# A change to a kernel

A Trainium2 kernel in raw Bass. Each change is traced through the code before it is run; then its result is given, and at the end why.

## The inputs

From the reference program:

~~~python
D_MODEL = 1024
BATCH = 1
SEQ = 512
DEPTH = 1
DEC_BATCH = 1
DEC_SEQ = 32
PAST_LEN = 1024
CHUNK = 64
Q_BLOCK = 128
EPS = 1e-6
GLA_HEADS = 4
GLA_DK = D_MODEL // 2 // GLA_HEADS
GLA_DV = D_MODEL // GLA_HEADS
GLA_RANK = 16
GLA_TAU = 16.0
GLA_CHUNK = 64
DIFF_HEADS = 8
DIFF_DH = D_MODEL // DIFF_HEADS // 2
DIFF_DV = 2 * DIFF_DH
N_GROUPS = 4
EXPERTS_PER_GROUP = 4
N_EXPERTS = N_GROUPS * EXPERTS_PER_GROUP
TOP_K = 2
D_EXPERT = 512
EXPERT_BLOCK = 128
GLA_QK = GLA_HEADS * GLA_DK
GLA_V = GLA_HEADS * GLA_DV
DIFF_QK = DIFF_HEADS * 2 * DIFF_DH
DIFF_V = DIFF_HEADS * DIFF_DV
IN_SIZES = (GLA_QK, GLA_QK, GLA_V, GLA_V, GLA_RANK, DIFF_QK, DIFF_QK, DIFF_V, D_MODEL, D_MODEL)
D_IN = sum(IN_SIZES)
kernel_name = "gla_diffattn_hmoe_streaming_step"
~~~

The reference program's inputs, by name, type and shape:

~~~text
x_prompt: float32 [1, 512, 1024]
x_sample: float32 [1, 32, 1024]
cache_k: float32 [1, 1, 1024, 8, 128]
cache_v: float32 [1, 1, 1024, 8, 128]
state_gla: float32 [1, 1, 4, 128, 256]
norm_mix: float32 [1, 1024]
w_in: float32 [1, 1024, 8208]
w_decay: float32 [1, 16, 512]
b_decay: float32 [1, 512]
gla_norm: float32 [1, 256]
w_proj_a: float32 [1, 1024, 1024]
lambda_q1: float32 [1, 64]
lambda_k1: float32 [1, 64]
lambda_q2: float32 [1, 64]
lambda_k2: float32 [1, 64]
diff_norm: float32 [1, 128]
w_proj_b: float32 [1, 1024, 1024]
w_out: float32 [1, 1024, 1024]
norm_ffn: float32 [1, 1024]
w_router_group: float32 [1, 1024, 4]
b_router_group: float32 [1, 4]
w_router_expert: float32 [1, 1024, 16]
b_router_expert: float32 [1, 16]
w_gate: float32 [1, 16, 1024, 512]
w_up: float32 [1, 16, 1024, 512]
w_down: float32 [1, 16, 512, 1024]
norm_final: float32 [1024]
~~~

## The kernel

This version passes the check below. Parts that the changes do not touch are left out, as marked.

~~~python
from contextlib import ExitStack
import concourse.bass as bass
from concourse import mybir
ALU = mybir.AluOpType
ACT = mybir.ActivationFunctionType
F32 = mybir.dt.float32
F16 = mybir.dt.float16
I32 = mybir.dt.int32
AX_X = mybir.AxisListType.X
P = 128
D = 1024
KC = D // P
TP = 512
TS = 32
NT = TP + TS
TILES = [(i * P, P) for i in range(TP // P)] + [(TP, TS)]
NTILE = len(TILES)
HALF = NT // 2
PAST = 1024
VBUF = 3
EPS = 1e-6
CHUNK = 64
GH, DK, DV = 4, 128, 256
RANK = 16
TAU = 16.0
NCH = TP // CHUNK + 1
DH, DVB = 8, 128
DQ = 64
LAM_INIT = 0.2
NG, EG = 4, 4
NE = NG * EG
FE = 512
CAP = 128
MORE = (NT - 1) // CAP
NOVF = 2 * NT // CAP
NBLK = NE + NOVF
PARTS, PART, PBUF = 6, KC * FE // 2, 3
BIG = 1e30
WC = 256
RING = 2
F32R = mybir.dt.float32r
C_QA, C_KA, C_VA, C_RA, C_CODE = 0, 512, 1024, 2048, 3072
# ... lines 43 to 69 left out
def build(nc, x_prompt, x_sample, cache_k, cache_v, state_gla, norm_mix, w_in, w_decay, b_decay, gla_norm, w_proj_a,
# ... lines 71 to 78 left out
    units_of = {}
    for u, d in enumerate(units):
        units_of.setdefault(d["kind"], []).append(u)
    h2_rows = nc.dram_tensor("h2_rows", (NT, D), F32)
    y_rows = nc.dram_tensor("y_rows", (NBLK * CAP, D), F32)
    h2_rows, y_rows = h2_rows.ap(), y_rows.ap()
    ctx = ExitStack()
    with ctx:
        def sem(name):
            return ctx.enter_context(nc.semaphore(name))
# ... lines 89 to 97 left out
        g_mix, g_gla, g_diff, b_dec = small[:, 0:8], small[:, 8:16], small[:, 16:17], small[:, 17:21]
        g_diff_s = small[:, 21:22]
        lamt = sb("lamt", [P, 4, DQ])
        lam = sb("lam", [P, 8])
        stat = sb("stat", [P, 64])
        wr = sb("wr", [P, KC, NG + NE])
        br = sb("br", [P, NG + NE])
        w_code = sb("w_code", [P, KC, RANK])
        w_dec = sb("w_dec", [RANK, GH * DK])
# ... lines 107 to 118 left out
        S = sb("S", [P, 2, GH, DV], stack=low)
        S_in = sb("S_in", [P, GH, DV], stack=low)
        kend = sb("kend", [P, NTILE, GH, DK], stack=low)
        att = sb("att", [P, GH, CHUNK], stack=low)
# ... lines 123 to 142 left out
        x0 = sb("x0", [P, NTILE, D], stack=xa)
# ... lines 144 to 148 left out
        wc_hi = sb("wc_hi", [P, KC, P], F32R, stack=gla)
        wc_lo = sb("wc_lo", [P, KC, P], F32R, stack=gla)
# ... lines 151 to 153 left out
        vb = sb("vb", [P, NTILE, DH * DVB], stack=dif)
        kb_rows = sb("kb_rows", [P, 2, D], stack=dif)
        dist = sb("dist", [P, TP], stack=dif)
        bias = sb("bias", [P, 2, TP + TS // 2], stack=dif)
# ... lines 158 to 160 left out
        att_st = sb("att_st", [P, 2, 8], stack=dif)
# ... lines 162 to 169 left out
        dist_s = sb("dist_s", [P, PAST + TS], stack=smp)
# ... lines 171 to 198 left out
        rt = sb("rt", [P, 12, NTILE * NE], stack=ex)
        rs = sb("rs", [P, 16, NTILE], stack=ex)
# ... lines 201 to 221 left out
        def rep(ap, axis, n):
            a = ap.unsqueeze(axis)
            shape = list(a.shape)
            shape[axis] = n
            return a.broadcast_to(shape)
# ... lines 227 to 229 left out
        bias_s = bias[:].rearrange("p a n -> p (a n)")
        scs = sc[:].rearrange("p k a n -> p k (a n)")
        pTs_v = kb_rows[:].rearrange("p a n -> p (a n)")[:, 0:(PAST // P + 1) * P].rearrange("p (c q) -> p c q", q=P)
# ... lines 233 to 239 stand in the diff
        s_dve = sem("s_dve")
        s_act = sem("s_act")
        s_lamp, s_lame = sem("s_lamp"), sem("s_lame")
        s_xsq, s_xrs = sem("s_xsq"), sem("s_xrs")
        s_h = sem("s_h")
        s_hx = sem("s_hx")
        s_hT = sem("s_hT")
        s_w = [sem(f"s_w{i}") for i in range(RING)]
        s_hi, s_lo = sem("s_hi"), sem("s_lo")
        s_wc_hi, s_wc = sem("s_wc_hi"), sem("s_wc")
# ... lines 250 to 252 left out
        s_ev = {"A": sem("s_evA"), "D": sem("s_evD")}
# ... lines 254 to 260 left out
        s_dS, s_S, s_o = sem("s_dS"), sem("s_S"), sem("s_o")
        s_osq, s_og = sem("s_osq"), sem("s_og")
# ... lines 263 to 269 stand in the diff
        s_scm, s_tt, s_exp = sem("s_scm"), sem("s_tt"), sem("s_exp")
        s_pr, s_px, s_pT, s_pvq = sem("s_pr"), sem("s_px"), sem("s_pT"), sem("s_pvq")
# ... lines 272 to 283 left out
        s_gd, s_ge, s_ed, s_ee = sem("s_gd"), sem("s_ge"), sem("s_ed"), sem("s_ee")
# ... lines 285 to 296 left out
        s_zero = sem("s_zero")
# ... lines 298 to 301 left out
        def hook(u, *what):
            hooks.setdefault(u, []).append(what)
        hook(units_of["ka"][-1], "code")
        for f in range(GH + 2):
            hook(units_of["va"][2 * f], "dec", f)
        for i in range(NTILE):
            hook(units_of["ra"][6 + i], "kend", i)
# ... lines 309 to 314 stand in the diff
            hook(last_wo[i], "h2", i)
            hook(last_wo[min(i + 1, NTILE - 1)], "router", i)
        first_qb, last_unit = units_of["qb"][0], len(units) - 1
        last_pa = units_of["pa"][-1]
        def kind_of(u):
            return units[u]["kind"]
        def tile_ring(n):
            return ring[:, n % RING]
# ... lines 323 to 327 left out
        def part_of(r, j):
            if not isinstance(r, int):
                return r * PARTS + (j - 2), (j + 1) % PBUF, j, r * 16 + (16 if j < 4 else 0)
            seq = j if r == 0 else PARTS * r - 2 + j - (4 if r == NE else 0) if r <= NE else PARTS * (r - 1) + j
            loads = r + (1 if j < 4 else 0) if r <= NE else r
            return seq, seq % PBUF, j, 16 * loads
        def third_after(r, j):
            if isinstance(r, int) and r == 0:
                return part_of(0, 3) if j == 0 else part_of(1, j - 1)
            if j < 3:
                return part_of(r, j + 3)
            if isinstance(r, int) and r == NE - 1:
                return part_of(NE, 4 + j - 3) if j < 5 else None
            return part_of(r + 1, j - 3)
        def emptied(eng, u):
            eng.wait_ge(s_ev[units[u]["eng"]], units[u]["count"])
        block = ctx.enter_context(nc.Block())
# ... lines 345 to 351 stand in the diff
                sp.dma_start(ring[:, n % RING, :].rearrange("p (c n) -> p c n", c=KC), src).then_inc(s_w[n % RING], 16)
            sp.wait_ge(s_unit, last_unit + 1)
            def load_part(e, j):
                w, n = ((w_gate, FE), (w_up, FE), (w_down, D))[j // 2]
                c = PART // n
                src = w[0, bass.ds(e, 1)].rearrange("a (c p) n -> p (a c) n", p=P)[:, c * (j % 2):c * (j % 2) + c]
                sp.dma_start(raw[:, j].rearrange("p (c n) -> p c n", c=c), src).then_inc(s_raw[j], 16)
            for j in range(PARTS):
                load_part(0, j)
            for j in range(4):
                sp.wait_ge(s_elo, part_of(0, j)[0] + 1)
                load_part(1, j)
            with sp.Fori(2, NE) as r:
                for j in range(PARTS):
                    before = part_of(r - 1, j)[0]
                    sp.wait_ge(s_elo, before + 1)
                    load_part(r if j < 4 else r - 1, j)
            for j in (4, 5):
                sp.wait_ge(s_elo, part_of(NE - 1, j)[0] + 1)
                load_part(NE - 1, j)
            sp.wait_ge(s_ovi, 1)
            n_ovf = sp.value_load(ovi[0:1, 0:1], min_val=0, max_val=NOVF)
            for i in range(NOVF):
                e = sp.value_load(ovi[0:1, 1 + i:2 + i], min_val=0, max_val=NE - 1)
                with sp.If(n_ovf > i):
                    sp.wait_ge(s_elo, PARTS * (NE + i))
                    for j in range(PARTS):
                        load_part(e, j)
            for i, (t0, n) in enumerate(TILES):
                sp.wait_ge(s_fo, i + 1)
                dst = y_prompt[0, t0:t0 + n] if i < NTILE - 1 else y_sample[0]
                sp.dma_start(dst, fo[0:n, i]).then_inc(s_out[i % 2], 16)
            sp.wait_ge(s_out[0], 48)
            sp.wait_ge(s_out[1], 32)
            for i in range(2):
                sp.wait_ge(s_kst[i], 16 * ((NTILE + 1 - i) // 2))
                sp.wait_ge(s_h2st[i], 16 * ((NTILE + 1 - i) // 2))
            sp.wait_ge(s_vst, 32)
            sp.wait_ge(s_Sst, 32)
        @block.gpsimd
        def _(pool):
            steps = [0]
            def step(ins):
                steps[0] += 1
                ins.then_inc(s_pool, 1)
                pool.wait_ge(s_pool, steps[0])
            step(pool.memset(ident[:], 0.0))
            step(pool.affine_select(out=ident[:], in_=ident[:], compare_op=ALU.not_equal, fill=1.0, base=0,
                                    pattern=[[-1, P]], channel_multiplier=1))
            step(pool.memset(ones[:], 1.0))
# ... lines 402 to 411 stand in the diff
                step(pool.affine_select(out=t, in_=t, compare_op=ALU.is_ge, fill=0.0, base=0,
                                        pattern=[[1, CHUNK]], channel_multiplier=-1))
            pool.tensor_copy(trimask[:], trif[:]).then_inc(s_const, 1)
# ... lines 415 to 420 stand in the diff
            pool.dma_start(new_s_p[0, 0].rearrange("h k v -> k h v"), S[:, 0]).then_inc(s_Sst, 16)
            pool.wait_ge(s_S, NCH)
# ... lines 423 to 426 left out
            step(pool.iota(dist[:], pattern=[[-1, TP]], base=TP - P, channel_multiplier=1,
                           allow_small_or_imprecise_dtypes=True))
# ... lines 429 to 435 stand in the diff
                pool.dma_start(dst.rearrange("t h d -> t (h d)"), kb_rows[0:n, i % 2]).then_inc(s_kst[i % 2], 16)
            emptied(pool, units_of["vb"][-1])
# ... lines 438 to 448 stand in the diff
                    pool.wait_ge(s_hpv, h - VBUF + 1)
# ... lines 450 to 460 stand in the diff
            pool.wait_ge(s_obT, DH + 2)
            for i in range(2):
                pool.wait_ge(s_kst[i], 16 * ((NTILE + 1 - i) // 2))
            pool.wait_ge(s_vst, 32)
            for i, (t0, n) in enumerate(TILES):
                src = x_prompt[0, t0:t0 + n] if i < NTILE - 1 else x_sample[0]
                pool.dma_start(x2[0:n, i], src).then_inc(s_x2[i], 16)
            pool.dma_start(gffn[:], norm_ffn.broadcast_to([P, D])).then_inc(s_g, 16)
            pool.dma_start(gfin[:], norm_final.unsqueeze(0).broadcast_to([P, D])).then_inc(s_g, 16)
# ... lines 470 to 479 left out
            def rows_in(i):
                n = TILES[i][1]
                pool.wait_ge(s_h2, i + 1)
                pool.dma_start(h2_rows[TILES[i][0]:TILES[i][0] + n], h2[0:n, i % 2]).then_inc(s_h2st[i % 2], 16)
# ... lines 484 to 487 left out
            for j in range(2):
                seq, buf, slot, _ = part_of(0, j)
                pool.wait_ge(s_ehi, seq + 1)
                pool.tensor_tensor(e_lo[:, buf], raw[:, slot], e_hi[:, buf].bitcast(F32), ALU.subtract).then_inc(s_elo, 1)
# ... lines 492 to 508 left out
            for i, (t0, n) in enumerate(TILES):
                for k in range(2):
                    pool.indirect_dma_start(yg[0:n, i, k], None, y_rows,
                                            bass.IndirectOffsetOnAxis(ysl[0:n, k, i:i + 1], 0)).then_inc(s_yg[i], 16)
        @block.scalar
        def _(act):
            steps = [0]
            def step(ins):
                steps[0] += 1
                ins.then_inc(s_act, 1)
                act.wait_ge(s_act, steps[0])
# ... lines 520 to 548 stand in the diff
                    act.wait_ge(s_unit, stage_units[n - 2][-1] + 1)
                act.activation(w_hi[:, n % 2], tile_ring(n), ACT.Copy).then_inc(s_hi, 1)
            def output_apart(hi, src):
                for c in range(0, KC, 2):
                    act.activation(hi[:, c:c + 2], src[:, c:c + 2], ACT.Copy).then_inc(s_ohi, 1)
            def do(what, i=0):
                if what == "code":
                    act.wait_ge(s_code_mm, 1)
                    act.activation(code[:].rearrange("r (b t) -> r b t", b=2), ps[0:RANK, 4:6, 0:HALF], ACT.Copy).then_inc(s_code, 1)
                elif what == "dec":
                    if i < GH:
                        act.wait_ge(s_dec_mm, i + 1)
                        act.activation(t1[:, i].rearrange("p (b t) -> p b t", b=2), ps[:, 4 + 2 * (i % 2):6 + 2 * (i % 2), 0:HALF],
                                       ACT.Abs, bias=b_dec[:, i:i + 1]).then_inc(s_abs, 1)
                        act.wait_ge(s_abs, i + 1)
                        step(act.activation(t1[:, i], t1[:, i], ACT.Exp, scale=-1.0))
                        act.activation(t1[:, i], t1[:, i], ACT.Ln, bias=ones[:, 0:1]).then_inc(s_ln, 1)
                    if 1 <= i <= GH:
# ... lines 567 to 573 left out
                        act.activation(ebl[:, f, 8:9], bT[:, f, NT - 1:NT], ACT.Exp, scale=1.0 / TAU).then_inc(s_exps, 1)
                elif what == "kend":
                    n = TILES[i][1]
                    act.wait_ge(s_ke_mm, i + 1)
                    act.activation(kend[0:n, i].rearrange("p h d -> p (h d)"), ps[0:n, 4 + i % 4], ACT.Copy).then_inc(s_ke, 1)
                elif what == "gla":
# ... lines 580 to 586 left out
                    act.activation(stat[0:n, 20:24], stat[0:n, 16:20], ACT.Sqrt, bias=eps[0:n], scale=1.0 / DV).then_inc(s_osq, 1)
                elif what == "kout":
# ... lines 589 to 592 left out
                    for k in range(2):
                        act.activation(kb_rows[0:n, i % 2, 512 * k:512 * k + 512], ps[0:n, b + k], ACT.Copy).then_inc(s_krow, 1)
                elif what == "attn":
                    attention()
                    act.wait_ge(s_obT, DH + 2)
# ... lines 598 to 612 left out
            def attention():
# ... lines 614 to 618 left out
                def sample_roots(g):
                    act.wait_ge(s_hpv, 4 * (g + 1))
                    if g:
                        act.wait_ge(s_bx, DH + g)
                    act.activation(ob[0:TS], ps[0:TS, 0], ACT.Square).then_inc(s_sqr, 1)
                    act.wait_ge(s_brs, g + 1)
                    act.activation(stat[0:TS, 28:32], stat[0:TS, 24:28], ACT.Sqrt, bias=eps[0:TS], scale=1.0 / DVB).then_inc(s_bsq, 1)
                k = 0
                for h in range(DH):
                    for q in range(4):
                        w = P * (q + 1)
                        act.wait_ge(s_tt, 2 * k + 2)
                        act.activation(sc[:, k % 2, 0, 0:w], sc[:, k % 2, 0, 0:w], ACT.Exp, bias=att_st[:, k % 2, 0:1],
                                       scale=-1.0, accum_out=att_st[:, k % 2, 2:3])
                        act.activation(sc[:, k % 2, 1, 0:w], sc[:, k % 2, 1, 0:w], ACT.Exp, bias=att_st[:, k % 2, 1:2],
                                       scale=-1.0, accum_out=att_st[:, k % 2, 3:4]).then_inc(s_exp, 1)
# ... lines 635 to 641 left out
                act.wait_ge(s_row, DH)
                act.activation(head_st[:, 1], head_st[:, 0], ACT.Sqrt, bias=eps[:], scale=1.0 / DVB).then_inc(s_bsq, 1)
                for h in range(0, DH, 2):
                    act.wait_ge(s_bx, h + 1)
                    act.activation(qbT[:, h, 0:TP], ps[:, h], ACT.Copy, scale=g_diff_s).then_inc(s_obT, 1)
                for g in range(2):
                    for j in range(4):
                        h = 4 * g + j
                        for b in range(2):
# ... lines 651 to 653 left out
                            act.activation(kcT[:, h % 2, 512 * b:512 * b + 512], ps[:, 6 + b], ACT.Copy).then_inc(s_kcT, 1)
# ... lines 655 to 662 left out
                    for b in range(3):
# ... lines 664 to 668 left out
                        act.activation(pTs_v[0:rows, 4 * b:4 * b + nb].rearrange("p c q -> p (c q)"),
                                       ps[0:rows, 6 + b % 2, 0:nb * P], ACT.Copy).then_inc(s_spT, 1)
                    sample_roots(g)
            def probs_out(k):
                w = P * (k % 4 + 1)
                act.wait_ge(s_px, k + 1)
                if k >= 2:
                    act.wait_ge(s_pvq, k - 1)
# ... lines 677 to 682 stand in the diff
                        act.wait_ge(s_Sst, 32)
                    act.wait_ge(s_unit, u + 1)
                    kind, a, b, bank = d["kind"], d["a"], d["b"], bank_of[u]
                    if d["token_major"]:
                        dst, src = rows_of({"va": va, "ra": ra, "vb": vb}[kind], d, bank)
                        act.activation(dst, src, ACT.Silu if kind == "ra" else ACT.Copy).then_inc(s_ev["A"], 1)
                    else:
                        f = WC // P * d["nth"] + a
                        cols = slice(HALF * b, HALF * b + HALF)
                        dst = {"qa": fmA[:, f % 8, cols], "ka": fmA[:, (GH + f) % 8, cols], "ga": mixT[:, f, cols], "qb": qbT[:, f, cols],
# ... lines 693 to 695 left out
                        elif kind == "qb":
                            act.activation(dst, ps[:, bank, 0:HALF], ACT.Copy, scale=-DQ ** -0.5).then_inc(s_ev["A"], 1)
                        else:
                            act.activation(dst, ps[:, bank, 0:HALF], ACT.Copy).then_inc(s_ev["A"], 1)
                if kind_of(u) == "pb":
                    a, b = d["a"], d["b"]
                    f = WC // P * d["nth"] + a
                    act.wait_ge(s_sum, u - units_of["pb"][0] + 1)
                    act.activation(m_hi[:, f, HALF * b:HALF * b + HALF], tmpm[:, b], ACT.Copy).then_inc(s_mhi, 1)
                if d["last"] and d["tile"] + RING < len(wtiles):
# ... lines 706 to 721 stand in the diff
            def silu(e, up):
                act.wait_ge(s_part, up[0] + 1)
                after(act, s_hh, e)
                act.activation(sg[:], ps[:, 0], ACT.Silu).then_inc(s_sg, 1)
            def h_out(e):
                act.wait_ge(s_at, e + 1)
                act.activation(hh_hi[:].rearrange("p c t -> p (c t)"), ps[:, 2], ACT.Copy).then_inc(s_hhi, 1)
            def y_out(e, slot, down):
                act.wait_ge(s_part, down[0] + 1)
                act.activation(yo[:, slot], ps[:, 6:8].rearrange("p b n -> p (b n)"), ACT.Copy).then_inc(s_y, 1)
# ... lines 732 to 737 left out
            def body(r, odd, last=False):
                part_hi(third_after(r, 0))
                h_out(r - 1)
                part_hi(third_after(r, 1))
                if not last:
                    x_out(r + 1, 1 - odd)
                part_hi(third_after(r, 2))
                part_hi(third_after(r, 3))
                silu(r, part_of(r, 3))
                part_hi(third_after(r, 4))
# ... lines 748 to 755 stand in the diff
            for j in range(1, 4):
                part_hi(third_after(0, j))
            silu(0, part_of(0, 3))
# ... lines 759 to 767 left out
            act.wait_ge(s_zero, 16 * NOVF)
# ... lines 769 to 783 left out
            act.activation(stat[:, 60:61], eps[:], ACT.Sqrt).then_inc(s_exdone, 1)
            for i, (t0, n) in enumerate(TILES):
                act.wait_ge(s_f, 2 * (i + 1))
                step(act.activation(sqf[0:n], x2[0:n, i], ACT.Square, accum_out=stat[0:n, 50 + i:51 + i]))
                act.activation(stat[0:n, 55 + i:56 + i], stat[0:n, 50 + i:51 + i], ACT.Sqrt, bias=eps[0:n], scale=1.0 / D).then_inc(s_fsq, 1)
        @block.tensor
        def _(pe):
# ... lines 791 to 794 left out
            pe.wait_ge(s_const, 1)
            for i, (t0, n) in enumerate(TILES):
                pe.wait_ge(s_h, i + 1)
                if i >= 2:
                    pe.wait_ge(s_hT, i - 1)
                b = 4 + 2 * (i % 2)
                transposes(n, [(ps[:, b + c // 4, P * (c % 4):P * (c % 4) + n], x0[0:n, i, P * c:P * c + P]) for c in range(KC)], s_hx)
            pe.wait_ge(s_hT, NTILE)
# ... lines 803 to 806 left out
            def do(what, i=0):
                n = TILES[i][1] if i < NTILE else 0
                t0 = TILES[i][0] if i < NTILE else 0
                if what == "code":
                    pe.wait_ge(s_wc, 1)
# ... lines 812 to 1075 left out
            for i in range(NOVF):
                with pe.If(n_ovf > i):
# ... lines 1078 to 1085 left out
                    for j in range(PARTS - 2, PARTS):
                        Dn(part_of(e + 1, j))
        @block.vector
        def _(dve):
            steps = [0]
            def step(ins):
                steps[0] += 1
# ... lines 1093 to 1106 stand in the diff
                step(dve.tensor_tensor(h_hi[:, :, t0:t0 + n], src, rep(g_mix, 2, n), ALU.mult))
                for c in range(KC):
# ... lines 1109 to 1121 stand in the diff
            def output_apart(lo, src, hi, done):
                for c in range(0, KC, 2):
                    dve.wait_ge(s_ohi, done + c // 2 + 1)
                    dve.tensor_tensor(lo[:, c:c + 2], src[:, c:c + 2], hi[:, c:c + 2].bitcast(F32), ALU.subtract).then_inc(s_olo, 1)
            def do(what, i=0):
                n = TILES[i][1] if i < NTILE else 0
                t0 = TILES[i][0] if i < NTILE else 0
                if what == "dec":
                    if i < GH:
                        dve.wait_ge(s_abs, i + 1)
                        src = ps[:, 4 + 2 * (i % 2):6 + 2 * (i % 2), 0:HALF]
                        dve.tensor_scalar(bT[:, i].rearrange("p (b t) -> p b t", b=2), src, b_dec[:, i:i + 1], 0.0, ALU.add, ALU.min).then_inc(s_dec_rd, 1)
                    if 1 <= i <= GH:
# ... lines 1135 to 1142 left out
                        dve.tensor_scalar(t2[:, f, TP:NT], bT[:, f, TP:NT], bT[:, f, NT - 1:NT], -1.0, ALU.subtract, ALU.mult).then_inc(s_delta, 1)
# ... lines 1144 to 1152 left out
                elif what == "gla":
                    chunks = [2 * i, 2 * i + 1] if i < NTILE - 1 else [NCH - 1]
                    m = CHUNK if i < NTILE - 1 else TS
                    for c in chunks:
# ... lines 1157 to 1159 left out
                        dve.wait_ge(s_mz, 1)
                        dve.wait_ge(s_zero, 16 * NOVF)
                        if c >= 2:
                            dve.wait_ge(s_o, c - 1)
                        dve.copy_predicated(att[rows, :, 0:m], rep(trimask[rows, 0:m], 1, GH),
                                            ps[rows, 4, 0:GH * CHUNK].rearrange("p (h t) -> p h t", h=GH)[:, :, 0:m]).then_inc(s_att, 1)
# ... lines 1166 to 1180 left out
                    step(dve.reciprocal(stat[0:n, 32:36], stat[0:n, 20:24]))
                    if i == 0:
                        emptied(dve, units_of["ra"][-1])
                    for h in range(GH):
                        last = dve.scalar_tensor_tensor(ra[0:n, i, DV * h:DV * h + DV], ps[0:n, 5 + h // 2, DV * (h % 2):DV * (h % 2) + DV],
                                                        stat[0:n, 32 + h:33 + h], ra[0:n, i, DV * h:DV * h + DV], ALU.mult, ALU.mult)
                    last.then_inc(s_og, 1)
# ... lines 1188 to 1193 stand in the diff
                elif what == "oa":
                    output_apart(oa_lo, fmA, oa_hi, 0)
                elif what == "h2":
                    dve.wait_ge(s_2sq, i + 1)
                    step(dve.reciprocal(stat[0:n, 45 + i:46 + i], stat[0:n, 45 + i:46 + i]))
# ... lines 1199 to 1203 left out
                    dve.scalar_tensor_tensor(h2[0:n, i % 2], x2[0:n, i], stat[0:n, 45 + i:46 + i], gffn[0:n], ALU.mult, ALU.mult).then_inc(s_h2, 1)
                elif what == "router":
                    dve.wait_ge(s_lgm, i + 1)
                    if i == 0:
# ... lines 1208 to 1217 stand in the diff
                    dve.tensor_copy(vb[:, 0:4, DVB * h:DVB * h + DVB],
                                    ps[:, 2 + 5 * (h % 2)].rearrange("p (q d) -> p q d", q=4)).then_inc(s_row, 1)
                def head_normed(h):
                    rows = vb[:, 0:4, DVB * h:DVB * h + DVB]
                    dve.tensor_tensor(rows, rows, rep(head_st[:, 2, 4 * h:4 * h + 4], 2, DVB), ALU.mult).then_inc(s_bo, 1)
                def sample_normed(g):
                    dve.wait_ge(s_sqr, DH + g + 1)
                    dve.tensor_reduce(stat[0:TS, 24:28], ob[0:TS].rearrange("p (q d) -> p q d", q=4), AX_X, ALU.add).then_inc(s_brs, 1)
                    dve.wait_ge(s_bsq, g + 2)
                    step(dve.reciprocal(stat[0:TS, 36:40], stat[0:TS, 28:32]))
                    dve.tensor_tensor(ob[0:TS].rearrange("p (q d) -> p q d", q=4), ps[0:TS, 0].rearrange("p (q d) -> p q d", q=4),
                                      rep(stat[0:TS, 36:40], 2, DVB), ALU.mult).then_inc(s_bo, 1)
                def head_out(k, dst, src):
                    dve.wait_ge(s_bx, k + 1)
                    dve.tensor_scalar(dst, src, g_diff_s, None, ALU.mult).then_inc(s_obT, 1)
                def combine(k):
# ... lines 1234 to 1239 left out
                    dve.scalar_tensor_tensor(sc[:, k % 2, 0, 0:w], sc[:, k % 2, 0, 0:w], st[:, 4:5], sc[:, k % 2, 1, 0:w],
                                             ALU.mult, ALU.add).then_inc(s_pr, 1)
                dve.wait_ge(s_vst, 32)
                k = 0
                for h in range(DH):
                    dve.wait_ge(s_bias, h + 1)
                    for q in range(4):
# ... lines 1247 to 1250 left out
                        for a in range(2):
                            dve.tensor_tensor_reduce(sc[:, k % 2, a, 0:w], ps[:, b + a, 0:w], bias[:, h % 2, TP - w:TP], 1.0, 3.0e38,
                                                     ALU.add, ALU.min, att_st[:, k % 2, a:a + 1]).then_inc(s_tt, 1)
# ... lines 1254 to 1259 left out
                head_rows(DH - 1)
                dve.wait_ge(s_row, DH)
                dve.wait_ge(s_bsq, 1)
                step(dve.reciprocal(head_st[:, 2], head_st[:, 1]))
                for h in range(4):
                    head_normed(h)
                for h in range(1, DH, 2):
                    head_out(h, qbT[:, h, 0:TP], ps[:, h])
# ... lines 1268 to 1274 stand in the diff
                    if g:
                        dve.wait_ge(s_spx, 3 * g)
                    for a in range(2):
                        dve.tensor_tensor_reduce(scs[:, a], ps[:, 3 * a:3 * a + 3].rearrange("p b n -> p (b n)")[:, 0:PAST + TS],
                                                 bias_s, 1.0, 3.0e38, ALU.add, ALU.min, att_st[:, g, a:a + 1]).then_inc(s_stt, 1)
                    st = att_st[:, g]
                    dve.wait_ge(s_sexp, g + 1)
                    step(dve.reciprocal(st[:, 4:6], st[:, 2:4]))
                    step(dve.tensor_tensor(st[:, 5:6], st[:, 5:6], lam[:, 4:5], ALU.mult))
                    step(dve.tensor_scalar(scs[:, 1], scs[:, 1], st[:, 5:6], None, ALU.mult))
                    dve.scalar_tensor_tensor(scs[:, 0], scs[:, 0], st[:, 4:5], scs[:, 1], ALU.mult, ALU.add).then_inc(s_spr, 1)
                    sample_normed(g)
# ... lines 1287 to 1292 stand in the diff
                        dve.wait_ge(s_Sst, 32)
                    dve.wait_ge(s_unit, u + 1)
                    kind, a, b, bank = d["kind"], d["a"], d["b"], bank_of[u]
                    if kind == "wo":
# ... lines 1297 to 1300 left out
                        dve.tensor_tensor(dst, src, dst, ALU.add).then_inc(s_ev["D"], 1)
                    elif d["token_major"]:
                        dst, src = rows_of({"va": va, "ra": ra, "vb": vb}[kind], d, bank)
                        dve.tensor_copy(dst, src).then_inc(s_ev["D"], 1)
                    else:
# ... lines 1306 to 1308 left out
                        if kind == "pa":
                            emptied(dve, u_of("ga", d["nth"], a, b))
                            dve.tensor_tensor(mixT[:, f, cols], src, mixT[:, f, cols], ALU.mult).then_inc(s_ev["D"], 1)
                        elif kind == "pb":
# ... lines 1313 to 1315 left out
                            dve.tensor_tensor(tmpm[:, b], mixT[:, f, cols], tmpm[:, b], ALU.add).then_inc(s_sum, 1)
                            dve.wait_ge(s_mhi, k + 1)
                            dve.tensor_tensor(m_lo[:, f, cols], tmpm[:, b], m_hi[:, f, cols].bitcast(F32), ALU.subtract).then_inc(s_ev["D"], 1)
                        elif kind == "qb":
                            dve.tensor_scalar(qbT[:, f, cols], src, -DQ ** -0.5, None, ALU.mult).then_inc(s_ev["D"], 1)
                        else:
                            dst = {"qa": fmA[:, f % 8, cols], "ka": fmA[:, (GH + f) % 8, cols], "kb": kbT[:, f, cols]}[kind]
                            dve.tensor_copy(dst, src).then_inc(s_ev["D"], 1)
                if d["last"] and d["tile"] + RING < len(wtiles):
# ... lines 1325 to 1332 left out
            dve.tensor_tensor(t3d(0, NG), gl, rep(rs[:, 0], 2, NG), ALU.subtract).then_inc(s_gd, 1)
# ... lines 1334 to 1487 left out
~~~

## The check

Each version is built for the chip and then run in the instruction-level simulator with its race detector on. The run must end, and the outputs must be finite and agree with the reference within bounds. A version can fail by a data race, a semaphore race, a deadlock, NaN or inf, wrong values, a read of memory that it has not written, or a refusal by the build. The simulator fills memory that was never written with NaN and refuses most reads of bytes that still belong to an earlier tile.

## Change 1, to the kernel above

~~~diff
--- before.py
+++ after.py
@@ -233,7 +233,7 @@
         def u_of(kind, nth, a, b):
             return next(u for u, d in enumerate(units) if (d["kind"], d["nth"], d["a"], d["b"]) == (kind, nth, a, b))
         s_x = [sem(f"s_x{i}") for i in range(NTILE)]
-        s_small = sem("s_small")
+        s_gmix, s_small = sem("s_gmix"), sem("s_small")
         s_wcode = sem("s_wcode")
         s_const = sem("s_const")
         s_pool = sem("s_pool")
@@ -263,7 +263,7 @@
         s_ox, s_oaT = sem("s_ox"), sem("s_oaT")
         s_Sst = sem("s_Sst")
         s_mz = sem("s_mz")
-        s_dist = sem("s_dist")
+        s_dist, s_dist_s = sem("s_dist"), sem("s_dist_s")
         s_bs = sem("s_bs")
         s_bias = sem("s_bias")
         s_kx, s_krow, s_kst, s_vst = sem("s_kx"), sem("s_krow"), [sem("s_kst0"), sem("s_kst1")], sem("s_vst")
@@ -309,6 +309,7 @@
             hook(units_of["ga"][3 * i + 2], "gla", i)
             hook(units_of["vb"][2 * i + 1], "kout", i)
         hook(units_of["ga"][-1], "oa")
+        hook(units_of["vb"][-1], "dist")
         hook(units_of["gb"][-1], "attn")
         last_wo = [units_of["wo"][-len(TILES[::2]) + i // 2] for i in range(NTILE)]
         for i in range(NTILE):
@@ -345,7 +346,26 @@
         @block.sync
         def _(sp):
             dram = {"w_in": w_in, "w_proj_a": w_proj_a, "w_proj_b": w_proj_b, "w_out": w_out}
+            def small_loads():
+                with nc.allow_non_contiguous_dma("a few parameter columns"):
+                    for h in range(GH):
+                        sp.dma_start(g_gla[:, 2 * h:2 * h + 2], gla_norm[0].rearrange("(c p) -> p c", p=P)).then_inc(s_small, 16)
+                    sp.dma_start(g_diff, diff_norm[0].rearrange("(c p) -> p c", p=P)).then_inc(s_small, 16)
+                    sp.dma_start(b_dec, b_decay[0].rearrange("(c p) -> p c", p=P)).then_inc(s_small, 16)
+                    for k, l in enumerate((lambda_q1, lambda_k1, lambda_q2, lambda_k2)):
+                        sp.dma_start(lamt[:, k], l.broadcast_to([P, DQ])).then_inc(s_small, 16)
+                    sp.dma_start(w_code[:], w_in[0, :, C_CODE:C_CODE + RANK].rearrange("(c p) n -> p c n", p=P)).then_inc(s_wcode, 16)
+                    sp.dma_start(w_dec[:], w_decay[0]).then_inc(s_wcode, 16)
+                    sp.dma_start(wr[:, :, 0:NG], w_router_group[0].rearrange("(c p) n -> p c n", p=P)).then_inc(s_wcode, 16)
+                    sp.dma_start(wr[:, :, NG:NG + NE], w_router_expert[0].rearrange("(c p) n -> p c n", p=P)).then_inc(s_wcode, 16)
+                    sp.dma_start(br[:, 0:NG], b_router_group.broadcast_to([P, NG])).then_inc(s_wcode, 16)
+                    sp.dma_start(br[:, NG:NG + NE], b_router_expert.broadcast_to([P, NE])).then_inc(s_wcode, 16)
+            with nc.allow_non_contiguous_dma("a few parameter columns"):
+                sp.dma_start(g_mix, norm_mix[0].rearrange("(c p) -> p c", p=P)).then_inc(s_gmix, 16)
+            sp.wait_ge(s_x[2], 16)
             for n, (name, col) in enumerate(wtiles):
+                if n == RING:
+                    small_loads()
                 if n >= RING:
                     sp.wait_ge(s_lo, n - RING + 1)
                 src = dram[name][0, :, col:col + WC].rearrange("(c p) n -> p c n", p=P)
@@ -402,10 +422,6 @@
             step(pool.memset(wc_hi[:].bitcast(F32), 0.0))
             step(pool.memset(wc_lo[:].bitcast(F32), 0.0))
             step(pool.memset(eps[:], EPS))
-            pool.wait_ge(s_mz, 1)
-            for i in range(NOVF):
-                pool.dma_start(y_rows[CAP * (NE + i):CAP * (NE + i + 1)].rearrange("p (a n) -> p a n", n=256),
-                               rep(att[:].rearrange("p h t -> p (h t)"), 1, D // 256)).then_inc(s_zero, 16)
             step(pool.memset(trif[:], 1.0))
             for a in range(2):
                 t = trif[64 * a:64 * a + 64, :]
@@ -415,6 +431,11 @@
             step(pool.memset(keep[:], 1.0))
             step(pool.memset(keep[:, 0:TP].rearrange("p (c t) -> p c t", t=CHUNK)[:, :, 0:1], 0.0))
             pool.memset(keep[:, TP:TP + 1], 0.0).then_inc(s_const, 1)
+            pool.wait_ge(s_mz, 1)
+            pool.wait_ge(s_hT, NTILE)
+            for i in range(NOVF):
+                pool.dma_start(y_rows[CAP * (NE + i):CAP * (NE + i + 1)].rearrange("p (a n) -> p a n", n=256),
+                               rep(att[:].rearrange("p h t -> p (h t)"), 1, D // 256)).then_inc(s_zero, 16)
             pool.wait_ge(s_ke_mm, NTILE)
             pool.dma_start(S_in[:], state_gla[0, 0].rearrange("h k v -> k h v")).then_inc(s_sin, 16)
             pool.wait_ge(s_S, NCH - 1)
@@ -429,7 +450,7 @@
             for j in range(4):
                 for g in range(2):
                     step(pool.memset(slope[32 * j:32 * j + 32, g:g + 1], 2.0 ** -(4 * g + j + 1)))
-            step(pool.memset(att_st[:], 0.0))
+            pool.memset(att_st[:], 0.0).then_inc(s_dist, 1)
             for i, (t0, n) in enumerate(TILES):
                 pool.wait_ge(s_krow, 2 * (i + 1))
                 dst = new_k_p[0, 0, t0:t0 + n] if i < NTILE - 1 else new_k_s[0, 0]
@@ -438,11 +459,18 @@
             emptied(pool, units_of["vb"][-2])
             pool.dma_start(new_v_p[0, 0].rearrange("(i p) h d -> p i (h d)", p=P), vb[:, 0:4]).then_inc(s_vst, 16)
             pool.dma_start(new_v_s[0, 0].rearrange("t h d -> t (h d)"), vb[0:TS, 4]).then_inc(s_vst, 16)
+            def head_bias(h):
+                pool.tensor_scalar(bias[:, h % 2, 0:TP], dist[:], 2.0 ** -(h + 1), None, ALU.mult).then_inc(s_bias, 1)
+            pool.wait_ge(s_bs, 1)
+            head_bias(0)
+            head_bias(1)
+            pool.wait_ge(s_bias, 2)
             pool.wait_ge(s_unit, units_of["gb"][-1] + 1)
             for j in range(4):
                 last = pool.iota(dist_s[32 * j:32 * j + 32], pattern=[[-1, PAST + TS]], base=PAST,
                                  channel_multiplier=1, allow_small_or_imprecise_dtypes=True)
-            last.then_inc(s_dist, 1)
+            last.then_inc(s_dist_s, 1)
+            pool.wait_ge(s_dist_s, 1)
             def load_cache(h):
                 pool.dma_start(kraw[:, h % 2], cache_k[0, 0, :, h, :].rearrange("(c p) d -> p c d", p=P)).then_inc(s_kc[h % 2], 16)
                 if h >= VBUF:
@@ -450,11 +478,9 @@
                 pool.dma_start(vc[:, h % VBUF], cache_v[0, 0, :, h, :].rearrange("(c p) d -> p c d", p=P)).then_inc(s_vc[h % VBUF], 16)
             for h in range(2):
                 load_cache(h)
-            pool.wait_ge(s_bs, 1)
-            for h in range(DH):
-                if h >= 2:
-                    pool.wait_ge(s_tt, 8 * (h - 1))
-                pool.tensor_scalar(bias[:, h % 2, 0:TP], dist[:], 2.0 ** -(h + 1), None, ALU.mult).then_inc(s_bias, 1)
+            for h in range(2, DH):
+                pool.wait_ge(s_tt, 8 * (h - 1))
+                head_bias(h)
             for h in range(2, DH):
                 pool.wait_ge(s_kcx, 2 * (h - 1))
                 load_cache(h)
@@ -520,29 +546,18 @@
             for i, (t0, n) in enumerate(TILES):
                 src = x_prompt[0, t0:t0 + n] if i < NTILE - 1 else x_sample[0]
                 act.dma_start(x0[0:n, i], src).then_inc(s_x[i], 16)
-            with nc.allow_non_contiguous_dma("a few parameter columns"):
-                act.dma_start(g_mix, norm_mix[0].rearrange("(c p) -> p c", p=P)).then_inc(s_small, 16)
-                for h in range(GH):
-                    act.dma_start(g_gla[:, 2 * h:2 * h + 2], gla_norm[0].rearrange("(c p) -> p c", p=P)).then_inc(s_small, 16)
-                act.dma_start(g_diff, diff_norm[0].rearrange("(c p) -> p c", p=P)).then_inc(s_small, 16)
-                act.dma_start(b_dec, b_decay[0].rearrange("(c p) -> p c", p=P)).then_inc(s_small, 16)
-                for k, l in enumerate((lambda_q1, lambda_k1, lambda_q2, lambda_k2)):
-                    act.dma_start(lamt[:, k], l.broadcast_to([P, DQ])).then_inc(s_small, 16)
-                act.dma_start(w_code[:], w_in[0, :, C_CODE:C_CODE + RANK].rearrange("(c p) n -> p c n", p=P)).then_inc(s_wcode, 16)
-                act.dma_start(w_dec[:], w_decay[0]).then_inc(s_wcode, 16)
-                act.dma_start(wr[:, :, 0:NG], w_router_group[0].rearrange("(c p) n -> p c n", p=P)).then_inc(s_wcode, 16)
-                act.dma_start(wr[:, :, NG:NG + NE], w_router_expert[0].rearrange("(c p) n -> p c n", p=P)).then_inc(s_wcode, 16)
-                act.dma_start(br[:, 0:NG], b_router_group.broadcast_to([P, NG])).then_inc(s_wcode, 16)
-                act.dma_start(br[:, NG:NG + NE], b_router_expert.broadcast_to([P, NE])).then_inc(s_wcode, 16)
             act.wait_ge(s_const, 1)
+            def scale_x(i):
+                n = TILES[i][1]
+                act.wait_ge(s_xrs, i + 1)
+                act.activation(x0[0:n, i], x0[0:n, i], ACT.Copy, scale=stat[0:n, 8 + i:9 + i]).then_inc(s_h, 1)
             for i, (t0, n) in enumerate(TILES):
                 act.wait_ge(s_x[i], 16)
                 step(act.activation(sq0[0:n], x0[0:n, i], ACT.Square, accum_out=stat[0:n, i:i + 1]))
                 act.activation(stat[0:n, 8 + i:9 + i], stat[0:n, i:i + 1], ACT.Sqrt, bias=eps[0:n], scale=1.0 / D).then_inc(s_xsq, 1)
-            act.wait_ge(s_wcode, 96)
-            act.activation(wc_hi[:, :, 0:RANK], w_code[:], ACT.Copy).then_inc(s_wc_hi, 1)
-            act.wait_ge(s_lamp, 1)
-            act.activation(lam[:, 2:4], lam[:, 0:2], ACT.Exp).then_inc(s_lame, 1)
+                if i:
+                    scale_x(i - 1)
+            scale_x(NTILE - 1)
             def take_apart(n):
                 act.wait_ge(s_w[n % RING], 16 * (n // RING + 1))
                 if n >= 2:
@@ -677,6 +692,10 @@
                 act.activation(pT[:, k % 2, 0:w], ps[:, k % 2, 0:w], ACT.Copy).then_inc(s_pT, 1)
             take_apart(0)
             take_apart(1)
+            act.wait_ge(s_wcode, 96)
+            act.activation(wc_hi[:, :, 0:RANK], w_code[:], ACT.Copy).then_inc(s_wc_hi, 1)
+            act.wait_ge(s_lamp, 1)
+            act.activation(lam[:, 2:4], lam[:, 0:2], ACT.Exp).then_inc(s_lame, 1)
             for u, d in enumerate(units):
                 if d["eng"] == "A":
                     if u == first_qb or (u == first_qb + 1):
@@ -706,16 +725,19 @@
                     take_apart(d["tile"] + RING)
                 for what in hooks.get(u, []):
                     do(*what)
-            act.wait_ge(s_gd, 1)
-            act.activation(rt[:, 0, 0:NTILE * NG], rt[:, 0, 0:NTILE * NG], ACT.Exp).then_inc(s_ge, 1)
-            act.wait_ge(s_ed, 1)
-            act.activation(rs[:, 8], rs[:, 8], ACT.Exp).then_inc(s_ee, 1)
             def part_hi(part):
                 if part:
                     seq, buf, slot, loads = part
                     act.wait_ge(s_raw[slot], loads)
                     after(act, s_part, seq - (PBUF - 1))
                     act.activation(e_hi[:, buf], raw[:, slot], ACT.Copy).then_inc(s_ehi, 1)
+            part_hi(part_of(0, 0))
+            act.wait_ge(s_gd, 1)
+            act.activation(rt[:, 0, 0:NTILE * NG], rt[:, 0, 0:NTILE * NG], ACT.Exp).then_inc(s_ge, 1)
+            part_hi(part_of(0, 1))
+            act.wait_ge(s_ed, 1)
+            act.activation(rs[:, 8], rs[:, 8], ACT.Exp).then_inc(s_ee, 1)
+            part_hi(part_of(0, 2))
             def x_out(e, slot):
                 act.wait_ge(s_xt, e + 1)
                 act.activation(x_hi[:, slot].rearrange("p c t -> p (c t)"), ps[:, 4:6].rearrange("p b n -> p (b n)"), ACT.Copy).then_inc(s_xhi, 1)
@@ -748,8 +770,6 @@
                 part_hi(third_after(r, 5))
                 after(act, s_yst[1 - odd], store_count(r - 1, 1 - odd))
                 y_out(r - 1, 1 - odd, part_of(r, 5))
-            for j in range(PBUF):
-                part_hi(part_of(0, j))
             x_out(0, 0)
             part_hi(third_after(0, 0))
             x_out(1, 1)
@@ -1093,14 +1113,16 @@
                 ins.then_inc(s_dve, 1)
                 dve.wait_ge(s_dve, steps[0])
             dve.memset(att[:], 0.0).then_inc(s_mz, 1)
-            dve.wait_ge(s_small, 16 * 11)
-            step(dve.tensor_tensor_reduce(lamt[:, 0], lamt[:, 0], lamt[:, 1], 1.0, 0.0, ALU.mult, ALU.add, lam[:, 0:1]))
-            dve.tensor_tensor_reduce(lamt[:, 2], lamt[:, 2], lamt[:, 3], 1.0, 0.0, ALU.mult, ALU.add, lam[:, 1:2]).then_inc(s_lamp, 1)
-            step(dve.tensor_scalar(g_diff_s, g_diff, 1.0 - LAM_INIT, None, ALU.mult))
+            def over_x_root(i):
+                n = TILES[i][1]
+                dve.wait_ge(s_xsq, i + 1)
+                dve.reciprocal(stat[0:n, 8 + i:9 + i], stat[0:n, 8 + i:9 + i]).then_inc(s_xrs, 1)
+            over_x_root(0)
+            over_x_root(1)
+            dve.wait_ge(s_gmix, 16)
             for i, (t0, n) in enumerate(TILES):
-                dve.wait_ge(s_xsq, i + 1)
-                step(dve.reciprocal(stat[0:n, 8 + i:9 + i], stat[0:n, 8 + i:9 + i]))
-                dve.tensor_scalar(x0[0:n, i], x0[0:n, i], stat[0:n, 8 + i:9 + i], None, ALU.mult).then_inc(s_h, 1)
+                if i + 2 < NTILE:
+                    over_x_root(i + 2)
                 dve.wait_ge(s_hx, i + 1)
                 b = 4 + 2 * (i % 2)
                 src = ps[:, b:b + 2].rearrange("p b (c t) -> p (b c) t", t=P)[:, :, 0:n]
@@ -1109,13 +1131,6 @@
                     last = dve.scalar_tensor_tensor(h_lo[:, c, t0:t0 + n], src[:, c], g_mix[:, c:c + 1],
                                                     h_hi[:, c, t0:t0 + n].bitcast(F32), ALU.mult, ALU.subtract)
                 last.then_inc(s_hT, 1)
-            dve.wait_ge(s_lame, 1)
-            step(dve.tensor_tensor(lam[:, 4:5], lam[:, 3:4], lam[:, 2:3], ALU.subtract))
-            step(dve.tensor_scalar(lam[:, 4:5], lam[:, 4:5], LAM_INIT, None, ALU.subtract))
-            dve.wait_ge(s_wc_hi, 1)
-            dve.tensor_tensor(wc_lo[:, :, 0:RANK], w_code[:], wc_hi[:, :, 0:RANK].bitcast(F32), ALU.subtract).then_inc(s_wc, 1)
-            dve.wait_ge(s_hT, NTILE)
-            dve.wait_ge(s_const, 2)
             def take_apart(n):
                 dve.wait_ge(s_hi, n + 1)
                 dve.tensor_tensor(w_lo[:, n % 2], tile_ring(n), w_hi[:, n % 2].bitcast(F32), ALU.subtract).then_inc(s_lo, 1)
@@ -1188,6 +1203,10 @@
                     dve.wait_ge(s_ox, i + 1)
                     dve.tensor_tensor(fmA[:, :, t0:t0 + n], ps[:, 5:7].rearrange("p b (c t) -> p (b c) t", t=P)[:, :, 0:n],
                                       rep(g_gla, 2, n), ALU.mult).then_inc(s_oaT, 1)
+                elif what == "dist":
+                    dve.wait_ge(s_dist, 1)
+                    step(dve.scalar_tensor_tensor(dist[:], dist[:], -1.0, dist[:], ALU.mult, ALU.max))
+                    dve.memset(dist[0:CHUNK, TP - CHUNK:TP], BIG).then_inc(s_bs, 1)
                 elif what == "attn":
                     attention()
                     output_apart(ob_lo, qbT, ob_hi, KC // 2)
@@ -1208,10 +1227,6 @@
                         dve.wait_ge(s_c2, 1)
                     dve.tensor_tensor(lg[0:n, i], ps[0:n, 5, 0:NG + NE], br[0:n], ALU.add).then_inc(s_lg, 1)
             def attention():
-                dve.wait_ge(s_dist, 1)
-                step(dve.scalar_tensor_tensor(dist[:], dist[:], -1.0, dist[:], ALU.mult, ALU.max))
-                step(dve.memset(dist[0:CHUNK, TP - CHUNK:TP], BIG))
-                dve.scalar_tensor_tensor(dist_s[:], dist_s[:], -1.0, dist_s[:], ALU.mult, ALU.max).then_inc(s_bs, 1)
                 def head_rows(h):
                     dve.wait_ge(s_sqr, h + 1)
                     dve.tensor_reduce(head_st[:, 0, 4 * h:4 * h + 4], ob[:].rearrange("p (q d) -> p q d", q=4), AX_X, ALU.add)
@@ -1268,7 +1283,8 @@
                     if h < 5:
                         head_normed(h + 3)
                         head_normed(h + 4)
-                dve.wait_ge(s_bs, 1)
+                dve.wait_ge(s_dist_s, 1)
+                step(dve.scalar_tensor_tensor(dist_s[:], dist_s[:], -1.0, dist_s[:], ALU.mult, ALU.max))
                 for g in range(2):
                     step(dve.tensor_scalar(bias_s, dist_s[:], slope[:, g:g + 1], None, ALU.mult))
                     dve.wait_ge(s_ssc, 4 * g + 4)
@@ -1287,6 +1303,16 @@
                     head_out(DH + g, qbT[:, 4 * g:4 * g + 4, TP:NT], ps[:, 0, 0:4 * TS].rearrange("p (j t) -> p j t", j=4))
             take_apart(0)
             take_apart(1)
+            dve.wait_ge(s_small, 16 * 10)
+            step(dve.tensor_tensor_reduce(lamt[:, 0], lamt[:, 0], lamt[:, 1], 1.0, 0.0, ALU.mult, ALU.add, lam[:, 0:1]))
+            dve.tensor_tensor_reduce(lamt[:, 2], lamt[:, 2], lamt[:, 3], 1.0, 0.0, ALU.mult, ALU.add, lam[:, 1:2]).then_inc(s_lamp, 1)
+            step(dve.tensor_scalar(g_diff_s, g_diff, 1.0 - LAM_INIT, None, ALU.mult))
+            dve.wait_ge(s_wc_hi, 1)
+            dve.tensor_tensor(wc_lo[:, :, 0:RANK], w_code[:], wc_hi[:, :, 0:RANK].bitcast(F32), ALU.subtract).then_inc(s_wc, 1)
+            dve.wait_ge(s_lame, 1)
+            step(dve.tensor_tensor(lam[:, 4:5], lam[:, 3:4], lam[:, 2:3], ALU.subtract))
+            step(dve.tensor_scalar(lam[:, 4:5], lam[:, 4:5], LAM_INIT, None, ALU.subtract))
+            dve.wait_ge(s_const, 2)
             for u, d in enumerate(units):
                 if d["eng"] == "D":
                     if u == first_qb or (u == first_qb + 1):
~~~

### Trace

1. Hunks in order.
- Semaphores `s_gmix`, `s_dist_s` added.
- New hook `"dist"` on the last `vb` unit.
- SP: loads `g_mix` (`s_gmix`), waits `s_x[2]`, issues `small_loads()` at `n == RING` (`s_small`, `s_wcode`).
- Pool: zeroing DMAs (`att` to `y_rows`, `s_zero`) move behind the second `s_const` increment and `s_hT >= NTILE`.
- Pool: `att_st` memset increments `s_dist`, its own wait gone.
- Pool: `head_bias(0)`, `(1)` move ahead of the `gb` wait; the `dist_s` iota uses `s_dist_s`.
- ACT: parameter DMAs removed; `scale_x` added (`x0`, `stat[8+i]`, `s_xrs`, `s_h`); `wc_hi` and `lam` work moves behind `take_apart(1)`.
- ACT: three `part_hi` calls move ahead of or between the router Exps.
- DVE: `over_x_root`; lam and `wc_lo` work moves behind `take_apart(1)`; `dve.wait_ge(s_hT, NTILE)` removed; `"dist"` handler; `dist_s` abs moves to the sample part.

2. `s_xrs` was already declared in the passing code (`s_xsq, s_xrs = ...`). Does another use exist? No printed line of the old code increments it; the left-out lines cannot be checked. On the printed lines it counts 1 to 5, one per tile.

3. Input-norm loop by hand. ACT: tile 0 Sqrt (`s_xsq`=1); tile 1 Sqrt (2), `scale_x(0)` needs `s_xrs>=1`; tile 2 Sqrt (3), `scale_x(1)` needs 2; tile 3 (4), `scale_x(2)` needs 3; tile 4 (5), `scale_x(3)` needs 4; `scale_x(4)` needs 5. DVE: roots 0 and 1 need `s_xsq` 1, 2. Trip 0: root 2 needs `s_xsq>=3`, which needs only `scale_x(0)` passed; then `s_hx>=1`, from PE after `s_h>=1`. Trip 1: root 3 needs `s_xsq>=4`, behind `scale_x(1)` (`s_xrs>=2`, met). Trip 2: root 4 needs 5, behind `scale_x(2)` (3, given in trip 0); `s_hx>=3` needs `s_hT>=1`, given in trip 0. Trip 4: `s_hx>=5` needs `s_h>=5` and `s_hT>=3`. No cycle.

4. Data in that loop. Square reads `x0[i]` under `step`, before `scale_x(i)` writes it. `stat[8+i]` passes Sqrt, `s_xsq`, reciprocal, `s_xrs`, Copy scale. PE reads `x0` after `s_h`. A `[n,1]` pointer as `scale` of Copy is an operand form; the skill page "ScalarE: Activation LUTs" allows per-partition scale operands, and `scale=g_diff_s` with `ACT.Copy` has the same form. `g_mix` is read after `s_gmix>=16`, one DMA alone on it.

5. Counts. `s_small`: 4+1+1+4 = 10 DMAs, 160 = `16 * 10`. `s_wcode`: 6 DMAs, 96. Both waits take the full total, so no partial count can meet them. `s_x[2]` has one DMA, 16; a second waiter changes nothing.

6. Does the late `small_loads()` block the ring? SP issues tiles 0, 1, then the small loads with no wait, then waits `s_lo>=1`. ACT `take_apart(0/1)` needs only `s_w`; DVE `take_apart(0/1)` needs `s_hi` 1, 2. Then ACT waits `s_wcode`, increments `s_wc_hi`, waits `s_lamp`; DVE waits `s_small`, increments `s_lamp`, waits `s_wc_hi`, then `s_lame`. Each increment precedes the wait that depends on it.

7. Readers of the small parameters on ACT. `b_dec` and `g_diff_s`: ACT passes `s_lamp>=1`, incremented after DVE passed `s_small`, so `b_dec` is landed. `g_diff_s` is written under a DVE `step`, far ahead of DVE increments ACT waits on in attention. `w_dec`, `wr`: PE waits `s_wc`, which follows `s_wc_hi` and so `s_wcode>=96`. `wc_lo` memset by Pool precedes `s_const` 1, which reaches DVE through `s_xsq`.

8. The removed `dve.wait_ge(s_hT, NTILE)`. It made DVE wait for its own `h_lo` writes. What follows now is `take_apart`, writing `w_lo`, reading the ring and `w_hi`. Can `w_lo` share bytes with `h_hi`, `h_lo` or `x0`? The allocations are left out. `h_hi`/`h_lo` stay live with `w_lo` in the matmuls, and DVE no longer touches `x0`. In the old ACT code `w_hi` writes came with no wait on PE's reads of `x0`, so the ring side was already apart from it. PE keeps `pe.wait_ge(s_hT, NTILE)`. Later DVE `step` waits cover the earlier instructions: the skill page "PSUM — Partial Sum Buffer" states VectorE's queue is strict FIFO.

9. Zeroing DMAs. They read `att` after `s_mz`; `s_hT>=5` depends on Pool only through `s_const` 1, already incremented, so Pool cannot stall it. DVE's first write to `att` after the memset, the `copy_predicated`, waits `s_zero >= 16*NOVF`, NOVF = 1088//128 = 8, unchanged. `s_const` 2 now comes before the DMAs and still follows the `keep` memsets.

10. `s_dist`. The `dist` iota and `slope` memsets are each under `step`, so all are complete before the `att_st` memset that increments `s_dist`. DVE waits it in `"dist"`, covering `dist`, `slope` and `att_st`. ACT's `accum_out` into `att_st` follows `s_tt`, behind that wait. Can `s_dist` depend on something after the last `vb` unit? In the old code Pool passed this point before `emptied(pool, vb[-1])` and before the `kout` stores, and lines 423 to 426 are left out; `kout` reuse at tile 2 needs `s_kst`, so Pool had to pass here during `vb`. The hook sits at the end of `vb`, later than that.

11. `"dist"` handler. The abs is in place under `step`; the memset follows and increments `s_bs` once. Hooks run on ACT, PE and DVE; ACT's `do` is an if/elif chain and PE's computes `TILES[0]`, so an unknown name falls through on the printed lines. Pool reaches `wait_ge(s_bs, 1)` after emptying `vb`; DVE's increment needs nothing further from Pool.

12. Early `bias` writes. `bias` is in stack `dif`, like `dist`, `vb`, `kb_rows`, written in the same phase. Could it overlap a buffer live during `gb`? Members of one stack get their own bytes, and the writes follow the GLA phase through the `vb` waits. DVE reads `bias[h%2]` after `s_bias>=h+1`; with both increments from one Pool queue and Pool waiting 2, h=0 needs 1, h=1 needs 2. h=2 waits `s_tt>=8` (head 0: 4 q × 2), h=7 waits 48 (head 5 done).

13. `dist_s` is in stack `smp`. The iota follows `s_unit >= gb[-1]+1` as before, and `s_bias>=2` closes the `dist` reads if bytes were shared. But h=2..7 still read `dist` later, as in the old order, so they are disjoint. The four iotas write separate quadrants; the last one carries the increment, the same edge formerly on `s_dist`. DVE waits `s_dist_s`, takes the abs under `step`, then reads. `bias_s` overwrites `bias` after all `s_bias` waits up to 8.

14. Early `part_hi`. Parts (0,0..2): seq 0,1,2, buf 0,1,2, loads 16. `s_raw` follows SP's `s_unit >= last_unit+1`. `e_hi` is now written before `s_gd`. Could it overlap something DVE still reads (`lg`, `x2`)? PE's unit reads are finished by `s_unit`; ACT has run all its hooks, the last `h2` and `router` among them. `e_hi`'s allocation is left out. `raw` is written from the same point in the old code. `s_raw` needs nothing from `s_ge`, so no cycle; `s_ehi` order is unchanged.

15. Weighing. Counts match, no wait cycle appears, new operands are legal. The riskiest access is the early `e_hi` write, bounded by `act.wait_ge(s_raw[slot], loads)` behind `sp.wait_ge(s_unit, last_unit + 1)`; next the early `bias` writes, closed by `pool.wait_ge(s_bs, 1)`. Unseen aliasing could still give a race. The forecast is a pass.

Verdict before the run: it passes the check (chance of passing: 62 in 100).

### Result

The version passed the check.

## Why change 1 passed

A near version failed with a data race:

~~~text
RaceCondition: Serialization hazard (Pool instruction with Q7 core 2 writing SBUF partitions 32-47 then Pool instruction with Q7 core 0 writing SBUF partitions 32-47): the earlier instruction is Pool instruction #48 and engine Pool is only synchronized with Pool instructions through #39 when the current instruction issues; two Q7 cores both reading, or both writing, the same 16 SBUF partitions at the same time can corrupt data and hang the Pool engine (seen on trn2 hardware). Make the Pool engine wait for the earlier instruction's completion before it issues the current one.
Earlier instruction:
[cut]
~~~

From that version to this one:

~~~diff
--- before.py
+++ after.py
@@ -465,4 +465,5 @@
             head_bias(0)
             head_bias(1)
+            pool.wait_ge(s_bias, 2)
             pool.wait_ge(s_unit, units_of["gb"][-1] + 1)
             for j in range(4):
@@ -470,4 +471,5 @@
                                  channel_multiplier=1, allow_small_or_imprecise_dtypes=True)
             last.then_inc(s_dist_s, 1)
+            pool.wait_ge(s_dist_s, 1)
             def load_cache(h):
                 pool.dma_start(kraw[:, h % 2], cache_k[0, 0, :, h, :].rearrange("(c p) d -> p c d", p=P)).then_inc(s_kc[h % 2], 16)
~~~

The weakest place is the Pool queue around the `dist_s` iotas. The rule comes from the message: two Pool instructions may not have different Q7 cores writing the same 16 partitions unordered, even in different tensors. Cores count from the operand's start partition. The Trainium skill, "GPSIMD Engine Reference", also says consecutive Pool instructions are no barrier between cores.

`head_bias` writes `bias` from partition 0, so core 2 writes 32-47. The iota on `dist_s[32 * j:32 * j + 32]` at j = 1 starts at 32, so core 0 writes 32-47. That matches the message. #48 is likely `head_bias(1)`: if #39 is the `att_st` memset, known through `s_bs`, five key stores and two value stores are 40-46 and the biases 47 and 48. `pool.wait_ge(s_bias, 2)` closes this; the `s_unit` wait evidently does not.

`pool.wait_ge(s_dist_s, 1)` closes the mirror case, iotas followed by `head_bias(2)`. `s_tt >= 8` does not cover it, since DVE waits on `s_dist_s` only in the sample part. A version lacking only this wait is not run.

Before the change every bias followed `pool.wait_ge(s_bs, 1)`, which DVE raised after waiting on the iotas' `s_dist`. The pass is a simulator result; a chip run is not run.

The trace in hindsight. The pass was forecast without the deciding cause: no step tested Q7 cores against partitions. One step is false in a detail: step 1 puts all three `part_hi` calls ahead of or between the router Exps, but `part_hi(part_of(0, 2))` stays behind both. This did not bear on the result. The counts hold (160, 96, NOVF 8, `s_tt` 8 and 48).

Step 13 came closest, but read `s_bias>=2` only as a guard "if bytes were shared", then found the buffers disjoint, and did not examine `pool.wait_ge(s_dist_s, 1)`. Step 15 credited `pool.wait_ge(s_bs, 1)` for the early `bias` writes; that line orders the `dist` reads, not the iotas that follow.

Steps 2, 8, 10, 12 and 14 rested on left-out lines or assumed allocation; step 8 also leaned on the old code. The result settles, for the simulator, the aliasing doubts on `w_lo`, `bias` and `e_hi`.

To carry over. Check both directions, and check whether a round trip through another engine supplied that wait before the move.
